# A change to a kernel

A Trainium2 kernel in Tile for eight cores. Each change is traced through the code before it is run; then its result is given, and at the end why.

## The inputs

From the reference program:

~~~python
D_MODEL = 1024
BATCH = 1
SEQ = 512
DEPTH = 1
CHUNK = 64
N_LEFT_CHUNKS = 8
BAND = (N_LEFT_CHUNKS + 1) * CHUNK
HEAD_DIM = 64
N_HEADS_A = 8
N_HEADS_B = 8
WIDTH_A = N_HEADS_A * HEAD_DIM
WIDTH_B = N_HEADS_B * HEAD_DIM
POOL_WINDOWS = (2, 4, 8, 16)
N_POOL_GROUPS = len(POOL_WINDOWS)
POOL_GROUP_DIM = D_MODEL // 8
WIDTH_C = N_POOL_GROUPS * POOL_GROUP_DIM
N_BRANCHES = 3
MAX_REL_DIST = 2 * CHUNK
REL_TABLE = MAX_REL_DIST + CHUNK
D_FF = 2816
CONV_WIDTH = 3
Q_BLOCK = 128
EPS = 1e-6
IN_SIZES = (WIDTH_A, WIDTH_A, WIDTH_A, WIDTH_B, WIDTH_B, WIDTH_B, WIDTH_C,
            N_BRANCHES * D_MODEL)
IN_COLS = sum(IN_SIZES)
IN_SPLITS = [int(v) for v in np.cumsum(IN_SIZES)[:-1]]
kernel_name = "hybrid_chunk_causal_gated_branches"
_drawn_inputs = setup_float32
def setup_float32(seed: int = 0) -> dict:
    key = jax.random.key(0)
    ks = jax.random.split(key, 20)
    f32 = jnp.float32
    n = lambda k, shape, s: jax.random.normal(k, shape, f32) * s
    L = DEPTH
    return {
        "x": n(ks[0], (BATCH, SEQ, D_MODEL), 1.0),
        "norm_mix": 1.0 + n(ks[1], (L, D_MODEL), 0.05),
        "w_in": n(ks[2], (L, D_MODEL, IN_COLS), D_MODEL ** -0.5),
        "b_gate": n(ks[3], (L, N_BRANCHES * D_MODEL), 0.1),
        "q_norm_a": 1.0 + n(ks[4], (L, HEAD_DIM), 0.05),
        "k_norm_a": 1.0 + n(ks[5], (L, HEAD_DIM), 0.05),
        "rel_bias_a": n(ks[6], (L, N_HEADS_A, REL_TABLE), 0.5),
        "w_pool": n(ks[7], (L, N_POOL_GROUPS, POOL_GROUP_DIM, POOL_GROUP_DIM), POOL_GROUP_DIM ** -0.5),
        "pool_scale": 1.0 + n(ks[8], (L, WIDTH_C), 0.1),
        "w_branch_a": n(ks[9], (L, WIDTH_A, D_MODEL), WIDTH_A ** -0.5),
        "w_branch_b": n(ks[10], (L, WIDTH_B, D_MODEL), WIDTH_B ** -0.5),
        "w_branch_c": n(ks[11], (L, WIDTH_C, D_MODEL), WIDTH_C ** -0.5),
        "w_out": n(ks[12], (L, D_MODEL, D_MODEL), D_MODEL ** -0.5),
        "norm_ffn": 1.0 + n(ks[13], (L, D_MODEL), 0.05),
        "w_up": n(ks[14], (L, D_MODEL, 2 * D_FF), D_MODEL ** -0.5),
        "conv_w": n(ks[15], (L, CONV_WIDTH, 2 * D_FF), CONV_WIDTH ** -0.5),
        "conv_b": n(ks[16], (L, 2 * D_FF), 0.02),
        "w_down": n(ks[17], (L, D_FF, D_MODEL), D_FF ** -0.5),
    }
def setup_float32(seed=0):
    import zlib
    import numpy as np
    out = dict(_drawn_inputs(seed))
    spreads = {}
    factors = {'q_norm_a': 8.0, 'k_norm_a': 8.0, 'conv_b': 4.229}
    for name, (base, spread) in spreads.items():
        noise = np.random.default_rng([zlib.crc32(name.encode()), seed]).standard_normal(out[name].shape)
        drawn = base * np.exp(spread * noise) if base else spread * noise
        out[name] = __import__('jax').numpy.asarray(drawn.astype(out[name].dtype))
    for name, factor in factors.items():
        out[name] = (out[name] * factor).astype(out[name].dtype)
    return out
def setup_inputs():
    return {k: jnp.asarray(v).astype(jnp.bfloat16) for k, v in setup_float32(0).items()}
~~~

## The kernel

This version passes the check below.

~~~python
import contextlib
import ml_dtypes
import numpy as np
import concourse.bass as bass
from concourse import mybir
from concourse.replica_groups import get_cc_xor_peer_info
AF = mybir.ActivationFunctionType
ALU = mybir.AluOpType
AX = mybir.AxisListType
BF = mybir.dt.bfloat16
FH = mybir.dt.float16
F32 = mybir.dt.float32
ALL = ("core_a", "core_b", "hbm")
G = [list(range(8))]
S = 512
D = 1024
EPS = 1e-6
FT = ((0, 128), (128, 128), (256, 96))
def input_shard_spec():
    return {
        "rel_bias_a": (None, ALL, None),
        "b_gate": (None, ALL),
        "pool_scale": (None, ALL),
        "w_down": (None, None, ALL),
    }
def _consts():
    n = np.arange(128)
    eye = (n[:, None] == n[None, :]).astype(np.float32)
    anti = (n[:, None] == 127 - n[None, :]).astype(np.float32)
    tri = np.where(n[:, None] >= n[None, :], -8.0, 0.0)
    strict = np.where(n[:, None] >= n[None, :], -1e30, 0.0)
    chunk = np.where((n[:, None] < 64) & (n[None, :] >= 64), -1e30, 0.0)
    return eye.astype(ml_dtypes.bfloat16), np.concatenate([anti, tri, strict, chunk], 1).astype(ml_dtypes.bfloat16)
def _bands():
    out = np.zeros((8, 128, 384), np.float32)
    t = np.arange(128)
    for c in range(8):
        win = (2, 4, 8, 16)[c // 2]
        for blk, first in ((0, True), (1, False)):
            cnt = np.minimum(t + 1, win) if first else np.full(128, win)
            inside = (t[:, None] <= t[None, :]) & (t[:, None] > t[None, :] - win)
            out[c, :, blk * 128:(blk + 1) * 128] = inside / cnt[None, :] - np.eye(128)
        out[c, :, 256:384] = ((t[:, None] - 128) > t[None, :] - win) / win
    return out.astype(np.float16)
def kernel(tc, ins, outs):
    nc = tc.nc
    out = outs[0]
    pid = nc.partition_id()
    eye, csts = _consts()
    eye_d = nc.inline_tensor(eye, "kc_eye")
    cst_d = nc.inline_tensor(csts, "kc_consts")
    band_d = nc.inline_tensor(_bands(), "kc_bands")
    ET = mybir.EngineType
    def mm(o, l, r, start=True, stop=True):
        return nc.tensor.matmul(o, l, r, start=start, stop=stop)
    with tc.sbuf_pool(name="sb", bufs=1) as sb, tc.psum_pool(name="ps", bufs=4) as psp, \
            tc.tile_pool(name="dr", bufs=1, space=bass.MemoryType.DRAM) as dr, \
            tc.sbuf_pool(name="wk", bufs=2) as wk, \
            tc.manual_schedule(engines={ET.PE, ET.Activation, ET.DVE, ET.SP, ET.Pool}):
        def pg(shape, dt=F32):
            return psp.tile(shape, dt, name="bank_g", tag="g")
        def pz(shape, dt=F32):
            return psp.tile(shape, dt, name="bank_z", tag="z")
        x = ins["x"]
        w_in = ins["w_in"][0].rearrange("(t p) c -> p t c", p=128)
        nc.scalar.preload_act_table_set("natural_log_exp_and_others")
        xt = sb.tile([128, 4, D], BF, name="xt", tag="big0")
        rows1 = sb.tile([8, 128], BF, name="rows1")
        idb = sb.tile([128, 128], BF, name="idb")
        cst = sb.tile([128, 512], BF, name="cst")
        band = sb.tile([128, 384], FH, name="band")
        wqkv = sb.tile([128, 8, 3, 2, 64], BF, name="wqkv")
        wu = sb.tile([128, 8, 128], BF, name="wu")
        wg = sb.tile([128, 8, 384], BF, name="wg")
        erow = sb.tile([1, 192], BF, name="erow")
        erel = sb.tile([1, 512], FH, name="erel")
        rows = sb.tile([16, 128], BF, name="rows")
        ext = dr.tile([1, 512], FH, name="ext")
        hk = sb.tile([128, 256], FH, name="hk")
        wp = sb.tile([128, 64], BF, name="wp")
        crow = sb.tile([8, 352], BF, name="crow")
        xo = sb.tile([64, D], BF, name="xo")
        def ldw(xx):
            for br in range(2):
                nc.sync.dma_start(out=wqkv[:, :, xx, br, :],
                                  in_=w_in[:, :, bass.ds(pid * 64 + (br * 1536 + xx * 512), 64)])
        nc.scalar.dma_start(out=rows1[:], in_=ins["norm_mix"][0].rearrange("(t p) -> t p", p=128))
        nc.gpsimd.dma_start(out=erow[:], in_=ins["rel_bias_a"][0])
        nc.gpsimd.memset(rows[:], 0.0)
        nc.gpsimd.dma_start(out=rows[0:1, 0:64], in_=ins["q_norm_a"][:, :])
        nc.gpsimd.dma_start(out=rows[1:2, 0:64], in_=ins["k_norm_a"][:, :])
        nc.gpsimd.dma_start(out=rows[2:3, 0:64], in_=ins["pool_scale"][:, :])
        nc.gpsimd.dma_start(out=rows[3:6, :], in_=ins["b_gate"][0].rearrange("(t p) -> t p", p=128))
        nc.gpsimd.dma_start(out=rows[6:14, :], in_=ins["norm_ffn"][0].rearrange("(t p) -> t p", p=128))
        nc.gpsimd.memset(erel[:], 0.0)
        nc.gpsimd.tensor_tensor(erel[0:1, 64:256], erow[:], erow[0:1, 191:192].broadcast_to([1, 192]), ALU.subtract)
        nc.gpsimd.dma_start(out=ext[:], in_=erel[:])
        fin = [sb.tile([128, 8, 128], BF, name=f"fin{b}") for b in range(4)]
        nc.sync.dma_start(out=idb[:], in_=eye_d[:, :])
        def ldx(i):
            nc.sync.dma_start(out=xt[:, i, :], in_=x[0, 128 * i:128 * (i + 1), :])
        for i in range(4):
            ldx(i)
        ldw(0)
        ldw(1)
        nc.sync.dma_start(out=cst[:], in_=cst_d[:, :])
        ldw(2)
        nc.sync.dma_start(out=wu[:], in_=w_in[:, :, bass.ds((pid // 2) * 128 + 3072, 128)])
        e0 = ext[0:1, 0:256]
        nc.sync.dma_start(out=hk[:], in_=bass.AP(tensor=e0.tensor, offset=e0.offset, ap=[[1, 128], [1, 256]]))
        for h in range(2):
            nc.sync.dma_start(out=wg[:, 4 * h:4 * h + 4], in_=w_in[:, 4 * h:4 * h + 4, bass.ds(pid * 384 + 3584, 384)])
        nc.sync.dma_start(out=band[:], in_=band_d[bass.ds(pid, 1), :, :].rearrange("o p c -> p (o c)"))
        nc.sync.dma_start(out=wp[:], in_=ins["w_pool"][0, bass.ds(pid // 2, 1), :, bass.ds((pid % 2) * 64, 64)]
                          .rearrange("o c e -> c (o e)"))
        fill = sb.tile([128, 640], BF, name="fill")
        nc.vector.memset(fill[:, 0:128], -8.0)
        nc.vector.memset(fill[:, 384:640], 1.0)
        eps = sb.tile([128, 1], F32, name="eps")
        nc.vector.memset(eps[:], EPS)
        nc.vector.memset(fill[:, 128:256], 0.0)
        nc.vector.memset(fill[0:64, 128:192], 1.0 / 64)
        nc.vector.memset(fill[64:128, 192:256], 1.0 / 64)
        nc.vector.memset(fill[:, 256:384], 1.0 / 1024)
        I = idb[:]
        J = cst[:, 0:128]
        TRI = cst[:, 128:256]
        STRICT = cst[:, 256:384]
        CHUNK = cst[:, 384:512]
        NEG8 = fill[:, 0:128]
        ON64 = fill[:, 128:256]
        ON1K = fill[:, 256:384]
        ONE = fill[:, 384:640]
        def warm(n, cols=512):
            for _ in range(n):
                wps = pg([128, 512])
                mm(wps[:, 0:cols], fill[:, 0:128], fill[:, 0:cols])
        warm(5)
        hT = sb.tile([128, 8, S], FH, name="hT", tag="big1")
        qps = pg([128, S])
        kps = pg([128, S])
        ss = sb.tile([128, 4], F32, name="ss")
        rs = sb.tile([128, 4], F32, name="rs")
        rhl = sb.tile([128, 2, 4], BF, name="rhl")
        rbs = sb.tile([128, S], F32, name="rbs")
        vec1 = sb.tile([128, 8], F32, name="vec1")
        tps = {}
        def stage_a(i):
            junk = wk.tile([128, D], BF, name="junk", bufs=1)
            nc.scalar.activation(junk[:], xt[:, i, :], AF.Square, scale=1.0 / 32, accum_out=ss[:, i:i + 1])
        def stage_t(i):
            tps[i] = pz([128, 8, 128], BF)
            for k in range(8):
                nc.tensor.transpose(tps[i][:, k, :], xt[:, i, 128 * k:128 * k + 128], I)
        def stage_e(i):
            nc.vector.tensor_tensor(hT[:, :, 128 * i:128 * i + 128], tps[i][:],
                                    vec1[:].unsqueeze(2).broadcast_to([128, 8, 128]), ALU.mult)
        def stage_q(i, xx, dst):
            sl = slice(128 * i, 128 * i + 128)
            for k in range(8):
                mm(dst[:, sl], wqkv[:, k, xx], hT[:, k, sl], k == 0, k == 7)
        vp1 = pg([128, 8])
        mm(vp1[:], rows1[:], idb[0:8, 0:8])
        nc.vector.tensor_copy(vec1[:], vp1[:])
        for i in range(4):
            stage_a(i)
            stage_t(i)
            stage_e(i)
        nc.scalar.activation(rs[:], ss[:], AF.Ln, bias=eps[:])
        nc.scalar.activation(rs[:], rs[:], AF.Exp, scale=-0.5)
        qa = sb.tile([128, S], FH, name="qa")
        ka = sb.tile([128, S], FH, name="ka")
        nc.gpsimd.memset(qa[64:128, :], 0.0)
        nc.gpsimd.memset(ka[64:128, :], 0.0)
        nc.gpsimd.tensor_copy(rhl[:, 0], rs[:])
        nc.gpsimd.tensor_tensor(rhl[:, 1], rs[:], rhl[:, 0], ALU.subtract)
        for b in range(4):
            nc.gpsimd.memset(fin[b][:], 0.0)
        stage_q(0, 0, qps)
        stage_q(1, 0, qps)
        stage_q(2, 0, qps)
        for i in range(3):
            stage_q(i, 1, kps)
        rb = pg([128, S])
        for i in range(4):
            for u in range(2):
                mm(rb[:, 128 * i:128 * i + 128], rhl[:, u, i:i + 1].broadcast_to([128, 128]), I, u == 0, u == 1)
        nc.scalar.copy(rbs[:], rb[:])
        stage_q(3, 0, qps)
        stage_q(3, 1, kps)
        qsc = sb.tile([128, S], FH, name="qsc")
        ksc = sb.tile([128, S], FH, name="ksc")
        nc.vector.tensor_tensor(qsc[:], qps[:], rbs[:], ALU.mult)
        nc.vector.tensor_tensor(ksc[:], kps[:], rbs[:], ALU.mult)
        vp = pz([128, 16], BF)
        nc.tensor.transpose(vp[:], rows[:], I[0:16, 0:16])
        vec = sb.tile([128, 16], F32, name="vec")
        nc.vector.tensor_copy(vec[:], vp[:])
        gffn = vec[:, 6:14]
        nbg = sb.tile([128, 3], F32, name="nbg")
        nc.gpsimd.tensor_scalar_mul(nbg[:], vec[:, 3:6], 0.5)
        psc = sb.tile([64, 1], F32, name="psc")
        nc.gpsimd.tensor_scalar_mul(psc[:], vec[0:64, 2:3], 0.5)
        gq = sb.tile([64, 1], F32, name="gq")
        nc.gpsimd.tensor_scalar_mul(gq[:], vec[0:64, 0:1], 0.125)
        gk = vec[0:64, 1:2]
        wb = []
        for n, nm in enumerate(("w_branch_c", "w_branch_b", "w_branch_a")):
            t = sb.tile([128, 4, D], BF, name=f"wb{n}")
            src = ins[nm][0].rearrange("(t p) d -> p t d", p=128)
            for h in range(2):
                nc.sync.dma_start(out=t[:, 2 * h:2 * h + 2], in_=src[:, 2 * h:2 * h + 2])
            wb.append(t)
        nc.sync.dma_start(out=xo[:], in_=x[0, bass.ds(pid * 64, 64), :])
        nc.sync.dma_start(out=crow[0:6, :],
                          in_=ins["conv_w"][0].rearrange("j (h c) -> h j c", h=2)[:, :, bass.ds(pid * 352, 352)])
        nc.sync.dma_start(out=crow[6:8, :],
                          in_=ins["conv_b"][0].rearrange("(h c) -> h c", h=2)[:, bass.ds(pid * 352, 352)])
        wo = sb.tile([128, 8, D], BF, name="wo")
        for h in range(4):
            nc.sync.dma_start(out=wo[:, 2 * h:2 * h + 2, :],
                              in_=ins["w_out"][0, 256 * h:256 * h + 256, :].rearrange("(t p) d -> p t d", p=128))
        w_up = ins["w_up"][0].rearrange("(t p) c -> p t c", p=128)
        sq = sb.tile([128, S], BF, name="sq")
        rr = sb.tile([128, S], F32, name="rr")
        zs, zc, sp, ws = {}, {}, {}, {}
        def W(j):
            return S - 128 * j
        def z_mm(j):
            mm(zs[j][:, 0:W(j)], ksc[64:128, 128 * j:128 * j + 128], qsc[64:128, 128 * j:S], True, False)
        def z_mask(j, last):
            mm(zs[j][:, 0:128], I, STRICT, False, last)
        def b_z(js):
            for j in js:
                zs[j] = pz([128, S])
                z_mm(j)
            for j in js:
                z_mask(j, True)
        def b_min(j):
            zc[j] = wk.tile([128, S], F32, name="zc", tag="f32w", bufs=5)
            nc.vector.tensor_scalar_min(zc[j][:, 0:W(j)], zs[j][:, 0:W(j)], 320.0)
        def b_e(j):
            nc.scalar.activation(zc[j][:, 0:W(j)], zc[j][:, 0:W(j)], AF.Exp, scale=0.125)
        def b_l(j):
            nc.scalar.activation(zc[j][:, 0:W(j)], zc[j][:, 0:W(j)], AF.Ln, bias=1.0)
        def b_sp(j):
            sp[j] = sb.tile([128, S], BF, name=f"sp{j}")
            nc.vector.scalar_tensor_tensor(sp[j][:, 0:W(j)], zs[j][:, 0:W(j)], 0.125, zc[j][:, 0:W(j)],
                                           ALU.mult, ALU.max)
        def b_c(j):
            z_mask(j, False)
            mm(zs[j][:, 0:W(j)], TRI, sp[j][:, 0:W(j)], False, j == 3)
            for jj in range(j + 1, 4):
                mm(zs[j][:, 128 * (jj - j):W(j)], NEG8, sp[jj][:, 0:W(jj)], False, jj == 3)
        def b_w(j):
            ws[j] = sb.tile([128, S], BF, name=f"w{j}")
            nc.scalar.activation(ws[j][:, 0:W(j)], zs[j][:, 0:W(j)], AF.Exp, scale=0.125)
        st, pm, pts = {}, {}, {}
        def a_s(i):
            n = 128 * (i + 1)
            st[i] = pg([128, S])
            s_ = st[i]
            mm(s_[:, 0:n], qa[:, 128 * i:128 * i + 128], ka[:, 0:n], True, False)
            mm(s_[:, 128 * i:n], hk[:, 0:128], J, False, False)
            if i > 0:
                mm(s_[:, 128 * (i - 1):128 * i], hk[:, 128:256], J, False, False)
            mm(s_[:, 128 * i + 64:n], I, CHUNK[:, 64:128], False, True)
        nms, sms = {}, {}
        def a_max(i):
            nms[i] = wk.tile([128, 1], F32, name="nm", bufs=4)
            nc.vector.tensor_reduce(nms[i][:], st[i][:, 0:128 * (i + 1)], AX.X, ALU.max, negate=True)
        def a_exp(i):
            n = 128 * (i + 1)
            pm[i] = wk.tile([128, S], BF, name="p", bufs=4)
            sms[i] = wk.tile([128, 1], F32, name="sm", bufs=4)
            nc.scalar.activation(pm[i][:, 0:n], st[i][:, 0:n], AF.Exp, bias=nms[i][:], accum_out=sms[i][:])
        def a_nrm(i):
            n = 128 * (i + 1)
            nc.vector.reciprocal(sms[i][:], sms[i][:])
            nc.vector.tensor_scalar_mul(pm[i][:, 0:n], pm[i][:, 0:n], sms[i][:])
        def a_t(i):
            pt = pg([128, 4, 128], BF)
            for j in range(i + 1):
                nc.tensor.transpose(pt[:, j, :], pm[i][:, 128 * j:128 * j + 128], I)
            pts[i] = wk.tile([128, 4, 128], BF, name="pts", bufs=4)
            nc.vector.tensor_copy(pts[i][:, 0:i + 1], pt[:, 0:i + 1])
        def a_pv(i):
            for j in range(i + 1):
                mm(oap[:, 128 * i:128 * i + 128], vv[:, j, 0:64], pts[i][:, j, :], j == 0, j == i)
        gt = sb.tile([128, 3, S], BF, name="gt")
        gps = {}
        def g_mm(b, k0, k1):
            if k0 == 0:
                gps[b] = pg([128, S])
            for k in range(k0, k1):
                mm(gps[b][:], wg[:, k, 128 * b:128 * b + 128], hT[:, k, :], k == 0, k == 7)
        gsc = sb.tile([128, 3, S], FH, name="gsc")
        def g_r(b):
            nc.vector.tensor_tensor(gsc[:, b, :], gps[b][:], rbs[:], ALU.mult)
        def g_t(b):
            nc.scalar.activation(gt[:, b, :], gsc[:, b, :], AF.Tanh, scale=0.5, bias=nbg[:, b:b + 1])
        def xchg(dst, src, stream, **kw):
            with tc.collective(replica_groups=G, shared_outs=[dst], sems=1, stream=stream) as cc:
                (recv,) = cc.sems
                inc = cc.remote_dma_broadcast_einops(dst, src, remote_sem=recv, **kw)
                cc.wait_inc(recv, inc, acquire=[dst])
        vv = sb.tile([128, 4, 128], BF, name="vv")
        uu = sb.tile([128, 4, 128], BF, name="uu")
        def v_mm(ps, i, w):
            sl = slice(128 * i, 128 * i + 128)
            for k in range(8):
                mm(ps[:, i, :], hT[:, k, sl], w(k), k == 0, k == 7)
        def v_w(k):
            return wqkv[:, k, 2]
        def u_w(k):
            return wu[:, k, :]
        oc = sb.tile([64, S], BF, name="oc")
        oa = sb.tile([64, S], BF, name="oa")
        ob = sb.tile([64, S], BF, name="ob")
        pl = sb.tile([128, S], BF, name="pl")
        gr = sb.tile([128, 8, 3, 64], BF, name="gr")
        orv = [sb.tile([64, 8, 64], BF, name=f"orv{n}") for n in range(3)]
        class Sends:
            def __init__(self, dsts, stream):
                self.stack = contextlib.ExitStack()
                self.cc = self.stack.enter_context(
                    tc.collective(replica_groups=G, shared_outs=dsts, sems=len(dsts) + 1, stream=stream))
                self.srcs = []
            def send(self, dst, src, **kw):
                cc = self.cc
                sem = cc.sems[len(self.srcs)]
                inc = cc.remote_dma_broadcast_einops(dst, src, remote_sem=sem, local_sem=cc.sems[-1], **kw)
                cc.wait_inc(sem, inc, acquire=[dst])
                self.srcs.append(src)
            def close(self):
                n = len(self.srcs) * nc.gpsimd.remote_dma_broadcast_local_sem_inc
                self.cc.wait_inc(self.cc.sems[-1], n, acquire_for_writing=self.srcs, block_collective=True)
                self.stack.close()
        mid = Sends([o[:] for o in orv] + [gr[:, :, 0:2], gr[:, :, 2]], "m")
        def o_send(n, o):
            mid.send(orv[n][:], o[:].rearrange("p (c s) -> p c s", c=8), rearrange="R p S s -> S p R s")
            return orv[n]
        vps = pg([128, 4, 128])
        nc.scalar.activation(sq[0:64, :], qsc[0:64, :], AF.Square)
        nc.scalar.activation(sq[64:128, :], ksc[0:64, :], AF.Square)
        v_mm(vps, 0, v_w)
        v_mm(vps, 1, v_w)
        b_z((3, 2, 1, 0))
        sps = pg([128, S])
        mm(sps[:], ON64, sq[:])
        v_mm(vps, 2, v_w)
        v_mm(vps, 3, v_w)
        ups = pg([128, 4, 128])
        for i in range(4):
            v_mm(ups, i, u_w)
        b_min(3)
        b_min(2)
        b_min(1)
        b_min(0)
        nc.scalar.activation(rr[:], sps[:], AF.Ln, bias=eps[:])
        nc.scalar.activation(rr[:], rr[:], AF.Exp, scale=-0.5)
        b_e(3)
        b_e(2)
        b_l(3)
        b_l(2)
        nc.vector.scalar_tensor_tensor(qa[0:64, :], qsc[0:64, :], gq[:], rr[0:64, :], ALU.mult, ALU.mult)
        nc.vector.scalar_tensor_tensor(ka[0:64, :], ksc[0:64, :], gk, rr[64:128, :], ALU.mult, ALU.mult)
        b_e(1)
        b_e(0)
        b_l(1)
        b_l(0)
        for i in range(4):
            nc.vector.tensor_scalar_mul(vv[:, i, :], vps[:, i, :], rs[:, i:i + 1])
        b_sp(3)
        b_sp(2)
        a_s(3)
        a_s(2)
        a_max(3)
        a_max(2)
        g_mm(0, 0, 4)
        z_mm(3)
        z_mm(2)
        b_c(3)
        b_c(2)
        a_exp(3)
        a_exp(2)
        b_sp(1)
        b_sp(0)
        for i in range(4):
            nc.scalar.activation(uu[:, i, :], ups[:, i, :], AF.Copy, scale=rs[:, i:i + 1])
        a_s(1)
        a_s(0)
        g_mm(0, 4, 8)
        z_mm(1)
        z_mm(0)
        b_c(1)
        b_c(0)
        a_max(1)
        a_max(0)
        b_w(3)
        b_w(2)
        a_exp(1)
        a_exp(0)
        b_w(1)
        b_w(0)
        g_r(0)
        a_nrm(3)
        a_nrm(2)
        a_nrm(1)
        a_nrm(0)
        nc.scalar.preload_act_table_set("silu_and_others")
        g_t(0)
        g_mm(1, 0, 8)
        g_r(1)
        g_t(1)
        ops_ = pz([64, S])
        for j in range(4):
            mm(ops_[:, 128 * j:S], vv[:, j, 64:128], ws[j][:, 0:W(j)], j == 0, j == 3)
        nc.vector.tensor_scalar_mul(ob[:], ops_[:], 0.5)
        o_send(1, ob)
        mid.send(gr[:, :, 0:2], gt[:, 0:2].rearrange("p b (c s) -> p b c s", c=8), rearrange="R p b S s -> S p R b s")
        pp = pg([128, S])
        for i in range(4):
            sl = slice(128 * i, 128 * i + 128)
            mm(pp[:, sl], uu[:, i, :], band[:, 0:128] if i == 0 else band[:, 128:256], True, i == 0)
            if i:
                mm(pp[:, sl], uu[:, i - 1, :], band[:, 256:384], False, True)
        nc.scalar.copy(pl[:], pp[:])
        cv = sb.tile([128, 3, 8], F32, name="cv")
        FS = (slice(0, 256, 2), slice(1, 256, 2), slice(256, 352))
        for i, (o, n) in enumerate(FT):
            cp = pz([128, 8], BF)
            nc.tensor.transpose(cp[0:n, :], crow[:, FS[i]], I[0:8, 0:8])
            nc.scalar.copy(cv[0:n, i, :], cp[0:n, :])
        for i in range(4):
            a_t(i)
        g_mm(2, 0, 4)
        mp = pg([64, S])
        mm(mp[:], wp[:], pl[:])
        nc.vector.tensor_scalar_mul(oc[:], mp[:], psc[:])
        o_send(0, oc)
        wug = sb.tile([128, 8, 352], BF, name="wug")
        wuv = sb.tile([128, 8, 352], BF, name="wuv")
        def ldu(w_, c0, h):
            hs_ = slice(4 * h, 4 * h + 4)
            nc.gpsimd.memset(w_[0:1, hs_, 0:1], 0.0)
            nc.sync.dma_start(out=w_[:, hs_], in_=w_up[:, hs_, bass.ds(pid * 352 + c0, 352)])
        g_mm(2, 4, 8)
        g_r(2)
        g_t(2)
        mid.send(gr[:, :, 2], gt[:, 2].rearrange("p (c s) -> p c s", c=8), rearrange="R p S s -> S p R s")
        oap = psp.tile([64, S], F32, name="oap", tag="z")
        for i in range(4):
            a_pv(i)
        okt = [sb.tile([128, 4, 64], BF, name=f"okt{n}") for n in range(3)]
        def okt_(n):
            nc.vector.tensor_copy(okt[n][0:64], orv[n][:, 0::2, :])
            nc.vector.tensor_copy(okt[n][64:128], orv[n][:, 1::2, :])
        okt_(1)
        nc.vector.tensor_scalar_mul(oa[:], oap[:], 0.5)
        okt_(0)
        o_send(2, oa)
        ldu(wug, 0, 0)
        ldu(wug, 0, 1)
        ldu(wuv, 2816, 0)
        ldu(wuv, 2816, 1)
        mid.close()
        gv = gr[:].rearrange("p r b s -> p (r b) s")
        ys = {}
        def y_mm(n, t0, t1):
            y = pg([128, t1 - t0, 64])
            for t in range(t0, t1):
                for j in range(4):
                    mm(y[:, t - t0, :], wb[n][:, j, 128 * t:128 * t + 128], okt[n][:, j, :], j == 0, j == 3)
            return y
        x2h = [pz([128, 4, 64]) for _ in range(2)]
        for h in range(2):
            for t in range(4):
                mm(x2h[h][:, t, :], xo[:, 512 * h + 128 * t:512 * h + 128 * t + 128], I[0:64, 0:64], t == 0, False)
        parts = {}
        for n, b in ((1, 1), (0, 2)):
            y = y_mm(n, 0, 8)
            m_ = sb.tile([128, 8, 64], BF, name=f"m{n}")
            parts[n] = m_
            ys[n] = y
        nc.vector.tensor_copy(okt[2][0:64], orv[2][:, 0::2, :])
        nc.scalar.copy(okt[2][64:128], orv[2][:, 1::2, :])
        mt = sb.tile([128, 8, 64], BF, name="mt")
        m_ = sb.tile([128, 8, 64], BF, name="m2")
        lo, hi = slice(0, 4), slice(4, 8)
        ya = {h: y_mm(2, h.start, h.stop) for h in (lo, hi)}
        def gate_mul(dst, n, b, h, y):
            nc.vector.scalar_tensor_tensor(dst[:, h], gv[:, 8 * b + h.start:8 * b + h.stop, :], 1.0, y, ALU.add, ALU.mult)
        gate_mul(parts[1], 1, 1, lo, ys[1][:, lo])
        gate_mul(parts[1], 1, 1, hi, ys[1][:, hi])
        for h in (lo, hi):
            gate_mul(parts[0], 0, 2, h, ys[0][:, h])
            nc.vector.tensor_tensor(parts[1][:, h], parts[1][:, h], parts[0][:, h], ALU.add)
            gate_mul(m_, 2, 0, h, ya[h][:])
            nc.vector.tensor_tensor(mt[:, h], parts[1][:, h], m_[:, h], ALU.add)
        for k0 in (0, 4):
            for h in range(2):
                for t in range(4):
                    c0 = 512 * h + 128 * t
                    for k in range(k0, k0 + 4):
                        mm(x2h[h][:, t, :], wo[:, k, c0:c0 + 128], mt[:, k, :], False, k == 7 and t == 3)
        sq2 = sb.tile([128, 8, 64], BF, name="sq2")
        x2b = sb.tile([128, 8, 64], BF, name="x2b")
        h2f = [sb.tile([128, 4, S + 2], FH, name=f"h2p{h}") for h in range(2)]
        for h in range(2):
            nc.gpsimd.memset(h2f[h][:, :, 0:2], 0.0)
        h2p = [t[:, :, 2:S + 2] for t in h2f]
        r2a = sb.tile([128, 8, 64], FH, name="r2a")
        x2r = sb.tile([128, 8, 64], BF, name="x2r")
        nx = Sends([h2p[0][:, 0:2], h2p[0][:, 2:4], h2p[1], r2a[:], x2r[:]], "n")
        nc.scalar.preload_act_table_set("natural_log_exp_and_others")
        for h in range(2):
            x2g = sb.tile([128, 4, 64], FH, name=f"x2g{h}")
            for q in ((slice(0, 2), slice(2, 4)) if h == 0 else (slice(0, 4),)):
                gf = gffn[:, 4 * h + q.start:4 * h + q.stop].unsqueeze(2).broadcast_to([128, q.stop - q.start, 64])
                nc.vector.tensor_tensor(x2g[:, q], x2h[h][:, q], gf, ALU.mult)
                nx.send(h2p[h][:, q].rearrange("p t (c s) -> p t c s", c=8), x2g[:, q], repeat="R p t s -> S p t R s")
            nc.scalar.activation(sq2[:, 4 * h:4 * h + 4], x2h[h][:], AF.Square)
        s2 = pz([128, 64])
        for t in range(8):
            mm(s2[:], ON1K, sq2[:, t, :], t == 0, t == 7)
        r2 = sb.tile([128, 64], F32, name="r2")
        r2b = sb.tile([128, 64], FH, name="r2b")
        nc.scalar.activation(r2[:], s2[:], AF.Ln, bias=eps[:])
        nc.scalar.activation(r2b[:], r2[:], AF.Exp, scale=-0.5)
        nx.send(r2a[:], r2b[:], repeat="R p s -> S p R s")
        for h in range(2):
            nc.scalar.copy(x2b[:, 4 * h:4 * h + 4], x2h[h][:])
        nc.scalar.preload_act_table_set("silu_and_others")
        nx.send(x2r[:], x2b[:], rearrange="R p S s -> S p R s")
        wdx = sb.tile([128, 8, 3, 2, 64], BF, name="wdx", tag="wqkv")
        wdx = wdx[:].rearrange("p t x b c -> p (t x b c)")
        wd = wdx[:, 0:2048].rearrange("p (r i c) -> p r i c", r=8, i=2)
        wd2 = wdx[:, 2048:3072].rearrange("p (r c) -> p r c", r=8)
        wdv = ins["w_down"][0].rearrange("(r f) c -> r f c", f=352)
        wdt = (wd[:, :, 0, :], wd[:, :, 1, :], wd2[0:96])
        nc.gpsimd.memset(wdx[0:1, 0:3072:256], 0.0)
        nc.sync.dma_start(out=wdx[:, 0:2048].rearrange("p (r c) -> p r c", r=8),
                          in_=wdv[:, 0:256, :].rearrange("r (p i) c -> p r (i c)", i=2))
        nc.sync.dma_start(out=wd2[0:96], in_=wdv[:, 256:352, :].rearrange("r p c -> p r c"))
        nx.close()
        r2v = r2a[:].rearrange("p r s -> p (r s)")
        warm(2)
        ag0 = sb.tile([128, 2, 8, 256], BF, name="ag0", tag="big0")
        ag1 = sb.tile([128, 2, 8, 256], BF, name="ag1", tag="big1")
        ag2 = sb.tile([128, 2, 8, 256], BF, name="ag2", tag="wb0")
        agh = {(i, h): t[0:FT[i][1], h] for i, t in enumerate((ag0, ag1, ag2)) for h in range(2)}
        ac = Sends(list(agh.values()) + [f[:] for f in fin], "a")
        fo = [sb.tile([128, 128], BF, name=f"fo{b}") for b in range(4)]
        def up0():
            up = [pg([128, S]) for _ in range(2)]
            for h in range(2):
                for wt, u in zip((wug, wuv), up):
                    for k in range(4 * h, 4 * h + 4):
                        mm(u[:], wt[:, k, FS[0]], h2p[h][:, k % 4, :], k == 0, k == 7)
            return up
        h2c = sb.tile([128, 4, S + 2], FH, name="h2c")
        nc.gpsimd.memset(h2c[:, :, 0:2], 0.0)
        h2z = [h2f[0], h2c]
        def scale(h, h0):
            eng = nc.gpsimd if h and h0 else nc.vector
            eng.tensor_tensor(h2z[h][:, :, h0 + 2:h0 + 258], h2p[h][:, :, h0:h0 + 256],
                              r2v[:, h0:h0 + 256].unsqueeze(1).broadcast_to([128, 4, 256]), ALU.mult)
        us = [sb.tile([128, S + 2], FH, name=f"us{n}") for n in range(2)]
        for n in range(2):
            nc.gpsimd.memset(us[n][:, 0:2], 0.0)
        def evac0(h0):
            for u, p in zip(us, up):
                nc.vector.tensor_tensor(u[:, h0 + 2:h0 + 258], p[:, h0:h0 + 256], r2v[:, h0:h0 + 256], ALU.mult)
        def upx(i, s0, pool):
            n = FT[i][1]
            pair = []
            for wt in (wug, wuv):
                u = pool([128, S])
                for k in range(8):
                    mm(u[0:n, 0:258], wt[:, k, FS[i]], h2z[k // 4][:, k % 4, s0:s0 + 258], k == 0, k == 7)
                pair.append(u)
            return pair
        def work(name, dt=FH, bufs=2):
            return wk.tile([128, 256], dt, name=name, bufs=bufs)
        class Glu:
            def __init__(self, i, pair, dst):
                self.i, self.pair, self.dst, self.n = i, pair, dst, FT[i][1]
                self.c, self.cf = {}, {}
            def w(self, half, j):
                return cv[0:self.n, self.i, 3 * half + j:3 * half + j + 1]
            def b(self, half):
                return cv[0:self.n, self.i, 6 + half:7 + half]
            def a(self, half, j):
                return self.pair[half][:, j:j + 256]
            def base(self, half):
                self.c[half] = work(f"c{half}")
                nc.scalar.activation(self.c[half][0:self.n], self.a(half, 2), AF.Identity, scale=self.w(half, 2),
                                     bias=self.b(half))
            def gate_act(self):
                self.base(0)
                self.t1 = work("ta0")
                nc.scalar.activation(self.t1[0:self.n], self.a(0, 1), AF.Copy, scale=self.w(0, 1))
            def gate_dve(self, eng):
                n = self.n
                t0, cf = work("tb0"), work("cf0")
                nc.vector.scalar_tensor_tensor(t0[0:n], self.a(0, 0), self.w(0, 0), self.t1[0:n], ALU.mult, ALU.add)
                eng.tensor_tensor(cf[0:n], t0[0:n], self.c[0][0:n], ALU.add)
                self.cf[0] = cf
            def silu(self):
                self.sg = work("sg")
                nc.scalar.activation(self.sg[0:self.n], self.cf[0][0:self.n], AF.Silu)
            def pool_base(self):
                self.c[1] = work("c1")
                nc.gpsimd.tensor_scalar(self.c[1][0:self.n], self.a(1, 2), self.w(1, 2), self.b(1), ALU.mult, ALU.add)
            def val(self):
                n = self.n
                t0, cf = work("tb1"), work("cf1")
                nc.vector.scalar_tensor_tensor(t0[0:n], self.a(1, 1), self.w(1, 1), self.c[1][0:n], ALU.mult, ALU.add)
                nc.vector.scalar_tensor_tensor(cf[0:n], self.a(1, 0), self.w(1, 0), t0[0:n], ALU.mult, ALU.add)
                self.cf[1] = cf
            def out(self):
                n = self.n
                act = work("act", BF, 6)
                nc.vector.tensor_tensor(act[0:n], self.sg[0:n], self.cf[1][0:n], ALU.mult)
                ac.send(self.dst, act[0:n], repeat="R p s -> S p R s")
        def down(i, b, last=False):
            n = FT[i][1]
            for r in range(8):
                a_ = agh[i, b // 2][:, r, 128 * (b % 2):128 * (b % 2) + 128]
                mm(dps[b][:], a_, wdt[i][:, r, :], False, last and r == 7)
            if last:
                nc.vector.tensor_copy(fo[b][:], dps[b][:])
        up = up0()
        scale(0, 0)
        scale(0, 256)
        scale(1, 0)
        scale(1, 256)
        evac0(0)
        evac0(256)
        gl = [Glu(0, [u[:, 256 * h:256 * h + 258] for u in us], agh[0, h]) for h in range(2)]
        for g in gl:
            g.gate_act()
            g.pool_base()
        for g in gl:
            g.gate_dve(nc.vector)
        gl[0].silu()
        for g in gl:
            g.val()
        for i, h, pool in ((1, 0, pg), (1, 1, pz), (2, 0, pz), (2, 1, pg)):
            n = FT[i][1]
            pair = upx(i, 256 * h, pool)
            g = Glu(i, [u[0:n, 0:258] for u in pair], agh[i, h])
            prev = gl[-1]
            if len(gl) == 2:
                gl[0].out()
            g.gate_act()
            prev.silu()
            g.base(1)
            g.gate_dve(nc.vector if (i, h) == (2, 1) else nc.gpsimd)
            prev.out()
            g.val()
            gl.append(g)
        gl[-1].silu()
        gl[-1].out()
        dps = []
        def dp(b, pool):
            dps.append(pool([128, 128]))
            mm(dps[b][:], x2r[:].rearrange("p r s -> p (r s)")[:, 128 * b:128 * b + 128], I, True, False)
            down(0, b)
        dp(0, pg)
        dp(1, pg)
        dp(2, pz)
        dp(3, pz)
        for b in (0, 1, 2):
            down(1, b)
        for b in (0, 1):
            down(2, b, True)
        down(1, 3)
        for b in (2, 3):
            down(2, b, True)
        cc = ac.cc
        fsem = cc.sems[len(ac.srcs):len(ac.srcs) + 4]
        for arm in tc.SwitchCoreId([ET.Pool]):
            chip = arm.logical - arm.logical % 8
            rank = arm.logical % 8
            peer = get_cc_xor_peer_info(arm.logical, rank, node_id_4=arm.node_id_4)
            for b in range(4):
                cc.remote_dma(fin[b][:, rank, :], fo[b][:], remote_sem=fsem[b], pid=peer.peer_pid,
                              routing_id=peer.peer_routing_id, dma_engine_mask=peer.peer_dma_mask)
            if rank == 0:
                total = 0
                for r in range(8):
                    m = get_cc_xor_peer_info(chip + r, r, node_id_4=arm.node_id_4).peer_dma_mask
                    total += bin(m).count("1")
                for b in range(4):
                    cc.wait_inc(fsem[b], total, acquire=[fin[b][:]])
        ac.close()
        for b in range(4):
            nc.sync.dma_start(out=out[0, 128 * b:128 * b + 128, :], in_=fin[b][:].rearrange("p r d -> p (r d)"))
~~~

## The check

Each version is built for the chip and then run in the instruction-level simulator with its race detector on. The run must end, and the outputs must be finite and agree with the reference within bounds. A version can fail by a data race, a semaphore race, a deadlock, NaN or inf, wrong values, a read of memory that it has not written, or a refusal by the build. The simulator fills memory that was never written with NaN and refuses most reads of bytes that still belong to an earlier tile. Tile gives a tile its slot at its first write; tiles of one tag take their slots in the order in which the code first writes them, while other ready work may be reordered; a deadlock over slots is found when the kernel is built.

## Change 1, to the kernel above

~~~diff
--- before.py
+++ after.py
@@ -84,7 +84,7 @@
             for br in range(2):
                 nc.sync.dma_start(out=wqkv[:, :, xx, br, :],
                                   in_=w_in[:, :, bass.ds(pid * 64 + (br * 1536 + xx * 512), 64)])
-        nc.scalar.dma_start(out=rows1[:], in_=ins["norm_mix"][0].rearrange("(t p) -> t p", p=128))
+        nc.gpsimd.dma_start(out=rows1[:], in_=ins["norm_mix"][0].rearrange("(t p) -> t p", p=128))
         nc.gpsimd.dma_start(out=erow[:], in_=ins["rel_bias_a"][0])
         nc.gpsimd.memset(rows[:], 0.0)
         nc.gpsimd.dma_start(out=rows[0:1, 0:64], in_=ins["q_norm_a"][:, :])
@@ -96,10 +96,11 @@
         nc.gpsimd.tensor_tensor(erel[0:1, 64:256], erow[:], erow[0:1, 191:192].broadcast_to([1, 192]), ALU.subtract)
         nc.gpsimd.dma_start(out=ext[:], in_=erel[:])
         fin = [sb.tile([128, 8, 128], BF, name=f"fin{b}") for b in range(4)]
-        nc.sync.dma_start(out=idb[:], in_=eye_d[:, :])
         def ldx(i):
             nc.sync.dma_start(out=xt[:, i, :], in_=x[0, 128 * i:128 * (i + 1), :])
-        for i in range(4):
+        ldx(0)
+        nc.sync.dma_start(out=idb[:], in_=eye_d[:, :])
+        for i in range(1, 4):
             ldx(i)
         ldw(0)
         ldw(1)
@@ -141,7 +142,7 @@
         kps = pg([128, S])
         ss = sb.tile([128, 4], F32, name="ss")
         rs = sb.tile([128, 4], F32, name="rs")
-        rhl = sb.tile([128, 2, 4], BF, name="rhl")
+        rhl = sb.tile([128, 4], FH, name="rhl")
         rbs = sb.tile([128, S], F32, name="rbs")
         vec1 = sb.tile([128, 8], F32, name="vec1")
         tps = {}
@@ -172,8 +173,7 @@
         ka = sb.tile([128, S], FH, name="ka")
         nc.gpsimd.memset(qa[64:128, :], 0.0)
         nc.gpsimd.memset(ka[64:128, :], 0.0)
-        nc.gpsimd.tensor_copy(rhl[:, 0], rs[:])
-        nc.gpsimd.tensor_tensor(rhl[:, 1], rs[:], rhl[:, 0], ALU.subtract)
+        nc.gpsimd.tensor_copy(rhl[:], rs[:])
         for b in range(4):
             nc.gpsimd.memset(fin[b][:], 0.0)
         stage_q(0, 0, qps)
@@ -183,15 +183,17 @@
             stage_q(i, 1, kps)
         rb = pg([128, S])
         for i in range(4):
-            for u in range(2):
-                mm(rb[:, 128 * i:128 * i + 128], rhl[:, u, i:i + 1].broadcast_to([128, 128]), I, u == 0, u == 1)
+            mm(rb[:, 128 * i:128 * i + 128], rhl[:, i:i + 1].broadcast_to([128, 128]), I)
         nc.scalar.copy(rbs[:], rb[:])
         stage_q(3, 0, qps)
         stage_q(3, 1, kps)
         qsc = sb.tile([128, S], FH, name="qsc")
-        ksc = sb.tile([128, S], FH, name="ksc")
+        ksc = sb.tile([64, S], FH, name="ksc")
+        kz = sb.tile([128, S], FH, name="kz")
+        nc.gpsimd.memset(kz[0:64, :], 0.0)
         nc.vector.tensor_tensor(qsc[:], qps[:], rbs[:], ALU.mult)
-        nc.vector.tensor_tensor(ksc[:], kps[:], rbs[:], ALU.mult)
+        nc.vector.tensor_tensor(kz[64:128], kps[64:128], rbs[64:128], ALU.mult)
+        nc.vector.tensor_tensor(ksc[:], kps[0:64], rbs[0:64], ALU.mult)
         vp = pz([128, 16], BF)
         nc.tensor.transpose(vp[:], rows[:], I[0:16, 0:16])
         vec = sb.tile([128, 16], F32, name="vec")
@@ -227,7 +229,7 @@
         def W(j):
             return S - 128 * j
         def z_mm(j):
-            mm(zs[j][:, 0:W(j)], ksc[64:128, 128 * j:128 * j + 128], qsc[64:128, 128 * j:S], True, False)
+            mm(zs[j][:, 0:W(j)], kz[:, 128 * j:128 * j + 128], qsc[:, 128 * j:S], True, False)
         def z_mask(j, last):
             mm(zs[j][:, 0:128], I, STRICT, False, last)
         def b_z(js):
@@ -434,21 +436,20 @@
             nc.scalar.copy(cv[0:n, i, :], cp[0:n, :])
         for i in range(4):
             a_t(i)
-        g_mm(2, 0, 4)
+        g_mm(2, 0, 8)
         mp = pg([64, S])
         mm(mp[:], wp[:], pl[:])
+        g_r(2)
         nc.vector.tensor_scalar_mul(oc[:], mp[:], psc[:])
         o_send(0, oc)
+        g_t(2)
+        mid.send(gr[:, :, 2], gt[:, 2].rearrange("p (c s) -> p c s", c=8), rearrange="R p S s -> S p R s")
         wug = sb.tile([128, 8, 352], BF, name="wug")
         wuv = sb.tile([128, 8, 352], BF, name="wuv")
         def ldu(w_, c0, h):
             hs_ = slice(4 * h, 4 * h + 4)
             nc.gpsimd.memset(w_[0:1, hs_, 0:1], 0.0)
             nc.sync.dma_start(out=w_[:, hs_], in_=w_up[:, hs_, bass.ds(pid * 352 + c0, 352)])
-        g_mm(2, 4, 8)
-        g_r(2)
-        g_t(2)
-        mid.send(gr[:, :, 2], gt[:, 2].rearrange("p (c s) -> p c s", c=8), rearrange="R p S s -> S p R s")
         oap = psp.tile([64, S], F32, name="oap", tag="z")
         for i in range(4):
             a_pv(i)
@@ -473,16 +474,22 @@
                 for j in range(4):
                     mm(y[:, t - t0, :], wb[n][:, j, 128 * t:128 * t + 128], okt[n][:, j, :], j == 0, j == 3)
             return y
-        x2h = [pz([128, 4, 64]) for _ in range(2)]
-        for h in range(2):
-            for t in range(4):
-                mm(x2h[h][:, t, :], xo[:, 512 * h + 128 * t:512 * h + 128 * t + 128], I[0:64, 0:64], t == 0, False)
+        x2q = []
+        def xo_mm(q):
+            x2q.append(pz([128, 2, 64]))
+            for t in range(2):
+                c0 = 256 * q + 128 * t
+                mm(x2q[q][:, t, :], xo[:, c0:c0 + 128], I[0:64, 0:64], t == 0, False)
+        for q in range(3):
+            xo_mm(q)
         parts = {}
         for n, b in ((1, 1), (0, 2)):
             y = y_mm(n, 0, 8)
             m_ = sb.tile([128, 8, 64], BF, name=f"m{n}")
             parts[n] = m_
             ys[n] = y
+            if n == 1:
+                xo_mm(3)
         nc.vector.tensor_copy(okt[2][0:64], orv[2][:, 0::2, :])
         nc.scalar.copy(okt[2][64:128], orv[2][:, 1::2, :])
         mt = sb.tile([128, 8, 64], BF, name="mt")
@@ -499,11 +506,11 @@
             gate_mul(m_, 2, 0, h, ya[h][:])
             nc.vector.tensor_tensor(mt[:, h], parts[1][:, h], m_[:, h], ALU.add)
         for k0 in (0, 4):
-            for h in range(2):
-                for t in range(4):
-                    c0 = 512 * h + 128 * t
+            for q in range(4):
+                for t in range(2):
+                    c0 = 256 * q + 128 * t
                     for k in range(k0, k0 + 4):
-                        mm(x2h[h][:, t, :], wo[:, k, c0:c0 + 128], mt[:, k, :], False, k == 7 and t == 3)
+                        mm(x2q[q][:, t, :], wo[:, k, c0:c0 + 128], mt[:, k, :], False, k == 7 and t == 1)
         sq2 = sb.tile([128, 8, 64], BF, name="sq2")
         x2b = sb.tile([128, 8, 64], BF, name="x2b")
         h2f = [sb.tile([128, 4, S + 2], FH, name=f"h2p{h}") for h in range(2)]
@@ -512,16 +519,16 @@
         h2p = [t[:, :, 2:S + 2] for t in h2f]
         r2a = sb.tile([128, 8, 64], FH, name="r2a")
         x2r = sb.tile([128, 8, 64], BF, name="x2r")
-        nx = Sends([h2p[0][:, 0:2], h2p[0][:, 2:4], h2p[1], r2a[:], x2r[:]], "n")
+        nx = Sends([h2p[0][:, 0:2], h2p[0][:, 2:4], h2p[1][:, 0:2], h2p[1][:, 2:4], r2a[:], x2r[:]], "n")
         nc.scalar.preload_act_table_set("natural_log_exp_and_others")
-        for h in range(2):
-            x2g = sb.tile([128, 4, 64], FH, name=f"x2g{h}")
-            for q in ((slice(0, 2), slice(2, 4)) if h == 0 else (slice(0, 4),)):
-                gf = gffn[:, 4 * h + q.start:4 * h + q.stop].unsqueeze(2).broadcast_to([128, q.stop - q.start, 64])
-                nc.vector.tensor_tensor(x2g[:, q], x2h[h][:, q], gf, ALU.mult)
-                nx.send(h2p[h][:, q].rearrange("p t (c s) -> p t c s", c=8), x2g[:, q], repeat="R p t s -> S p t R s")
-            nc.scalar.activation(sq2[:, 4 * h:4 * h + 4], x2h[h][:], AF.Square)
-        s2 = pz([128, 64])
+        for q in range(4):
+            x2g = sb.tile([128, 2, 64], FH, name=f"x2g{q}")
+            gf = gffn[:, 2 * q:2 * q + 2].unsqueeze(2).broadcast_to([128, 2, 64])
+            nc.vector.tensor_tensor(x2g[:], x2q[q][:], gf, ALU.mult)
+            nx.send(h2p[q // 2][:, 2 * (q % 2):2 * (q % 2) + 2].rearrange("p t (c s) -> p t c s", c=8), x2g[:],
+                    repeat="R p t s -> S p t R s")
+            nc.scalar.activation(sq2[:, 2 * q:2 * q + 2], x2q[q][:], AF.Square)
+        s2 = pg([128, 64])
         for t in range(8):
             mm(s2[:], ON1K, sq2[:, t, :], t == 0, t == 7)
         r2 = sb.tile([128, 64], F32, name="r2")
@@ -529,8 +536,8 @@
         nc.scalar.activation(r2[:], s2[:], AF.Ln, bias=eps[:])
         nc.scalar.activation(r2b[:], r2[:], AF.Exp, scale=-0.5)
         nx.send(r2a[:], r2b[:], repeat="R p s -> S p R s")
-        for h in range(2):
-            nc.scalar.copy(x2b[:, 4 * h:4 * h + 4], x2h[h][:])
+        for q in range(4):
+            nc.scalar.copy(x2b[:, 2 * q:2 * q + 2], x2q[q][:])
         nc.scalar.preload_act_table_set("silu_and_others")
         nx.send(x2r[:], x2b[:], rearrange="R p S s -> S p R s")
         wdx = sb.tile([128, 8, 3, 2, 64], BF, name="wdx", tag="wqkv")
~~~

### Trace

1. The hunks, in order.
- `rows1` load: queue moves from ACT to Pool.
- `idb` load: moves behind `ldx(0)` on SP.
- `rhl`: `[128, 2, 4]` BF becomes `[128, 4]` FH. The residual row goes, and `rb` takes one matmul per slice instead of two.
- `ksc`: shrinks to 64 partitions. A new `kz` `[128, S]` FH holds zeros below and the B-branch keys above. `z_mm` contracts 128 rows.
- Gate 2: `g_mm(2, 0, 8)` runs in one piece. `g_r(2)` precedes `oc`, and `g_t(2)` and its send follow `o_send(0, oc)`.
- `x2h` (two z tiles) becomes `x2q` (four z tiles `[128, 2, 64]`), the fourth after `y_mm(1, ...)`. The `wo` loop is re-indexed.
- `nx`: five destinations become six. `x2g` is per quarter, `s2` moves from tag z to tag g, and the `x2b` copies go by quarter.

2. Loads. `rows1` is a plain bf16 copy, legal from Pool; the Trainium skill's DMA page ties only transposes to SP/ACT. Its reader is `mm(vp1[:], rows1[:], idb[0:8, 0:8])`, a tracked read of a tile with one writer. `idb` is first read there too, and its DMA is still ahead of that line in the code. Both reads wait for the data.

3. `rhl`. The writer is `nc.gpsimd.tensor_copy(rhl[:], rs[:])`, SBUF to SBUF with an fp32-to-fp16 cast. No `rhl[:, 1]` or `rhl[:, u, ...]` remains. For i = 0, 1, 2, 3 the matmul takes `rhl[:, i:i + 1].broadcast_to([128, 128])` against bf16 `I`. The unchanged line `mm(s_[:, 128 * i:n], hk[:, 0:128], J, ...)` already pairs fp16 with bf16, and neither operand is fp32. Each call has start and stop at their `True` defaults: each clears the bank's bits but not its data, so the four slices keep their values.
Is the lost residual too much? x has spread 1, so rs is near 1, and fp16 rounding is at most about 2^-11 relative. The product `qsc` is rounded to fp16 anyway. A branch-B logit moves by some 1e-3 relative, less than the bf16 rounding of `sp` and `ws`. The v and u scaling still uses fp32 `rs`. No wrong value arises here.

4. `kz` and `ksc`. Rows 0–63 are written by `nc.gpsimd.memset(kz[0:64, :], 0.0)`; rows 64–127 by `tensor_tensor(kz[64:128], kps[64:128], rbs[64:128], ALU.mult)`. That instruction has one PSUM input and one SBUF input, all starting at partition 64. `ksc` takes `kps[0:64]` and `rbs[0:64]`.
Does anything still read `ksc[64:128]`? The readers are `AF.Square` on `ksc[0:64, :]` and the `ka` line on `ksc[0:64, :]`; the old reader in `z_mm` now takes `kz`. Closed.
The product over 128 rows adds 0 × `qsc[0:64]`. `qsc` is written whole and finite, so the added term is 0 and not NaN. Shapes at j = 3: stationary `kz[:, 384:512]`, moving `qsc[:, 384:512]`, output `zs[3][:, 0:128]`. At j = 0: output 512 columns, one bank. The second round of `z_mm` reopens the bank with start True after `b_min` and `b_sp` read it, then `z_mask(j, False)` and `b_c` accumulate as before. The two writers of `kz` touch different partitions, and the matmul waits on both.

5. SBUF. `kz` adds 1024 bytes per partition, `rhl` shrinks, and four `x2g` of 256 B equal two of 512 B. Summing the tiles gives about 195,000 bytes against roughly 208 KiB (212,992) usable: some 17 KiB to spare. Space closes.

6. Gate 2 and the `mid` sends. `send` picks `cc.sems[len(self.srcs)]`, so call order matters. Old order: ob, gt[0:2], oc, gt[2], oa. New order: ob, gt[0:2], oc, then `mid.send(gr[:, :, 2], ...)`, then oa. The order is the same, so indices 0–4 map identically on every core, with `sems[-1]` local. The `ldu` calls still come after `o_send(2, oa)`, so the Pool order of memsets and sends is unchanged.
In tag g the allocation order stays pp, four `pt`, gps[2], mp. `g_r(2)` reads gps[2] after k = 7 with stop. DVE then does `oc` from mp. Could PE and DVE block each other? PE issues `g_mm(2)`, then mp, which waits on `pl` from ACT; ACT's copy precedes `g_t(2)` in its queue. No cycle.

7. z slots (four banks). After `cp` three times comes `oap`, then x2q[0], x2q[1], x2q[2]. The predecessors of those slots are `ops_`, read by the DVE multiply into `ob`, and the three `cp` tiles, read by ACT copies, all earlier in the code. With `oap` live, four slots are full. `xo_mm(3)` needs `oap` released, and the release is `nc.vector.tensor_scalar_mul(oa[:], oap[:], 0.5)`.
Can PE stall that reader? DVE's order is `okt_(1)`, `oa`, `okt_(0)`. `okt_(1)` waits on remote `ob`, which each core sends before any of this. `a_pv` precedes `xo_mm(3)` on PE. PE's wait therefore leads only to earlier work. Next, the `(1, 1, pz)` pair in `upx` needs x2q slots. Their last readers are the ACT copies to `x2b`, issued well before `up0`, and those wait on matmuls, on earlier ACT work and on the DVE multiplies that read the same tiles. No deadlock in z.

8. g slots. ys[1], ys[0], ya[lo], ya[hi] fill four banks. `s2 = pg([128, 64])` is the fifth and takes ys[1]'s, whose last reader is `gate_mul(parts[1], 1, 1, hi, ys[1][:, hi])`. That DVE work precedes `mt`, and PE needs `mt` for the `wo` products before `s2` anyway. `warm(2)` and `up0` follow, three of their four tiles taking slots whose readers are `gate_mul` lines, the fourth the slot of `s2` or of a `warm` tile. The Ln on `s2` frees its bank. This also closes.

9. x2q accumulation. For q = 0: t = 0 starts and clears the bits of the 2 KiB bank; t = 1 with start False finds clear bits and overwrites. A tile is padded to a bank, so no neighbour shares the clear. Could x2q[3] inherit old bits? Its t = 0 matmul has start True. In the `wo` loop q = 0, t = 0 uses columns 0–127; q = 1, t = 1 uses 384–511; q = 3, t = 1 uses 896–1023, matching feature tile 2q + t. Stop falls at k = 7, t = 1, the last write to each bank.

10. Quarter readers. `gffn[:, 2 * q:2 * q + 2]` reaches 6:8 at q = 3, inside eight columns. DVE multiply, ACT Square and ACT copy touch one bank; the Trainium skill's PSUM page makes read against read a collision, but these are accesses to one tile, which Tile's bank tracking serializes. `sq2` and `x2b` are written over 0:2, 2:4, 4:6, 6:8, fully covered before the `ON1K` loop and the send.

11. `nx`. Destinations: h2p[0] halves, h2p[1] halves, r2a, x2r: six, with seven semaphores. The calls are four quarters, then r2a, then x2r, indices 0–5; the local one is index 6. `close` multiplies by `len(self.srcs)` = 6. At q = 3 the destination is `h2p[1][:, 2:4]`, `p t (c s)` with t = 2, matching `x2g` `[128, 2, 64]`. The four slices together cover what `up0` and `scale` read, each with its own acquire. The sources are four distinct tags, so none is overwritten in flight.

12. No fault was found. The riskiest new access is x2q[3] taking `oap`'s bank, closed by the earlier `oa` multiply; next is `s2` in tag g, closed by `gate_mul` on ys[1]. The fp16 `rs` is small against the existing rounding. The forecast is that the version passes.

Verdict before the run: it passes the check (chance of passing: 88 in 100).

### Result

The version passed the check.

## Why change 1 passed

A near version deadlocked:

~~~text
concourse.bass_interp.DeadlockException: Deadlock detected!
Tile bank_z_913 (needed by I-914, InstMatmult from kernel.py::55) is waiting for a slot of tag 'z' of pool 'ps' (bufs=4); all of that tag's slots are held by bank_z_689, bank_z_692, bank_z_695, bank_z_732.
If the tiles on a line above must be live at the same time, raise bufs= for their tag or give some of them another tag.
Core 0, ins I-915, InstMatmult from kernel.py::55 deadlocked waiting for instruction I-914, InstMatmult from kernel.py::55 to start in instruction I-915
Core 0, ins I-916, InstMatmult from kernel.py::55 deadlocked waiting for instruction I-915, InstMatmult from kernel.py::55 to start in instruction I-916
[cut]
~~~

From that version to this one:

~~~diff
--- before.py
+++ after.py
@@ -529,5 +529,5 @@
                     repeat="R p t s -> S p t R s")
             nc.scalar.activation(sq2[:, 2 * q:2 * q + 2], x2q[q][:], AF.Square)
-        s2 = pz([128, 64])
+        s2 = pg([128, 64])
         for t in range(8):
             mm(s2[:], ON1K, sq2[:, t, :], t == 0, t == 7)
~~~

The riskiest place is the PSUM slot of `s2`. Change 1 makes four z tiles live, `x2q[0]` to `x2q[3]`, in a pool with `bufs=4`. Each is needed until its last reader, `nc.scalar.copy(x2b[:, 2 * q:2 * q + 2], x2q[q][:])`. Those copies stand after `nc.scalar.activation(r2[:], s2[:], AF.Ln, ...)` on ACT, whose order `tc.manual_schedule` fixes.

With `s2 = pz([128, 64])`, the first `ON1K` matmul waits for a z slot. The slot waits for a copy, the copy stands behind the Ln, and the Ln waits for that matmul. The message says this of I-914: `bank_z_913` waits while four z tiles hold every slot. Those four are likely the `x2q` tiles and I-914 the first `s2` matmul; the printed part names neither, and the ACT lines are cut.

`s2 = pg([128, 64])` breaks the cycle. In tag g the four holders are `ys[1]`, `ys[0]` and the two `ya` tiles. Their readers are `gate_mul` lines on DVE, which feed `mt`, and the second `wo` matmuls need `mt` before `s2` is reached. The deciding rule comes from the message and the code's order: a fifth tile of a tag needs a slot whose release does not depend on that tile. Such a deadlock is found at build, so no program reaches a chip.

The trace in hindsight. The forecast was right. Step 8 decided it: `s2` is the fifth g tile and `ys[1]`, last read by `gate_mul(parts[1], 1, 1, hi, ys[1][:, hi])`, frees the slot. Step 7 rightly follows `oap` into `x2q[3]`. Neither step spells out that tag z would have closed a cycle through the `x2b` copies. The space total, recounted, is about 195,000 bytes, as step 5 says. The pass settles step 3's question about fp16 `rs` within the check's bounds, and step 7's and step 8's slot orders. No step rests on left-out lines.

To carry over. When a change splits PSUM tiles so that one tag's slots are all live, check for each later tile of that tag whether the reader that frees a slot stands, on its in-order engine, behind a reader of the new tile.
